# A change to a kernel

A Trainium2 kernel in raw Bass. Each change is traced through the code before it is run; then its result is given, and at the end why.

## The inputs

From the reference program:

~~~python
D_MODEL = 1024
BATCH = 1
SEQ = 128
DEPTH = 1
DEC_BATCH = 1
DEC_SEQ = 512
PAST_LEN = 128
GRID_W = 64
HR = 4
DK_R = 128
DV_R = 128
RET_CHUNK = 64
HG = 4
DK_G = 64
DV_G = 128
GATE_RANK = 16
GLA_TAU = 16.0
GLA_CHUNK = 16
MIX_W = HR * DV_R + HG * DV_G
IN_SIZES = (HR * DK_R, HR * DK_R, HR * DV_R, HR * DV_R,
            HG * DK_G, HG * DK_G, HG * DV_G, HG * DV_G,
            GATE_RANK, GATE_RANK)
IN_COLS = sum(IN_SIZES)
N_GROUPS = 4
EXPERTS_PER_GROUP = 8
N_EXPERTS = N_GROUPS * EXPERTS_PER_GROUP
TOP_K_INNER = 2
D_EXPERT = 256
ROPE_BASE = 10000.0
EPS = 1e-6
kernel_name = 'hybrid_retention_gla_hmoe_diffusion_step'
~~~

The reference program's inputs, by name, type and shape:

~~~text
x_prompt: float32 [1, 128, 1024]
x_sample: float32 [1, 512, 1024]
state_ret_fwd: float32 [1, 1, 4, 128, 128]
state_ret_bwd: float32 [1, 1, 4, 128, 128]
state_gla_fwd: float32 [1, 1, 4, 64, 128]
state_gla_bwd: float32 [1, 1, 4, 64, 128]
c: float32 [1, 1024]
c_ctx: float32 [1024]
w_ada: float32 [1, 1024, 6144]
b_ada: float32 [1, 6144]
norm1_w: float32 [1, 1024]
w_in: float32 [1, 1024, 3616]
ret_decay_fwd: float32 [1, 4]
ret_decay_bwd: float32 [1, 4]
ret_norm_w: float32 [1, 512]
gla_gate_w_fwd: float32 [1, 16, 256]
gla_gate_b_fwd: float32 [1, 256]
gla_gate_w_bwd: float32 [1, 16, 256]
gla_gate_b_bwd: float32 [1, 256]
gla_norm_w: float32 [1, 512]
w_out: float32 [1, 1024, 1024]
norm2_w: float32 [1, 1024]
router_group_w: float32 [1, 1024, 4]
router_group_b: float32 [1, 4]
router_expert_w: float32 [1, 1024, 32]
router_expert_b: float32 [1, 32]
expert_w_gate: float32 [1, 32, 1024, 256]
expert_w_up: float32 [1, 32, 1024, 256]
expert_w_down: float32 [1, 32, 256, 1024]
final_norm_w: float32 [1024]
~~~

## The kernel

This version passes the check below. Parts that the changes do not touch are left out, as marked.

~~~python
from contextlib import ExitStack
import concourse.bass as bass
from concourse import mybir
P = 128
D = 1024
KC = D // P
N_LAT = 512
N_CTX = 128
T = N_LAT + N_CTX
TILES = T // P
CTX = TILES - 1
LT = N_LAT // P
HEADS = 4
# ... lines 14 to 18 left out
EPG = NE // NG
# ... lines 20 to 26 left out
ITEM = 256
# ... lines 28 to 34 left out
IN_ITEMS = [("gq", 2048, 256), ("gk", 2304, 256), ("glr", 3584, 32),
# ... lines 36 to 42 left out
C_TRI = C_ONES + P
C_IOTA = C_TRI + P
C_TOK = C_IOTA + 64 + 9
C_GAT = C_TOK + TILES
C_SCA = C_GAT + 2 * TILES
# ... lines 48 to 54 stand in the diff
I32 = mybir.dt.int32
U32 = mybir.dt.uint32
ALU = mybir.AluOpType
ACT = mybir.ActivationFunctionType
AX = mybir.AxisListType.X
class Steps:
    def __init__(self, sem, order):
        self.sem, self.order, self.n = sem, list(order), 0
    def done(self, ins, key):
        assert self.order[self.n] == key, (self.order[self.n], key)
        self.n += 1
        ins.then_inc(self.sem, 1)
    def wait(self, eng, key):
        eng.wait_ge(self.sem, self.order.index(key) + 1)
def rots_after(i, c):
    seq = [(i, c) for i in range(3, 7) for c in range(2)] + [(7, 0)]
    return seq[seq.index((i, c)) - 1] if (i, c) in seq[1:] else None
def rest_after(i):
    return [0, 1] if i == 0 else [i + 1]
# ... lines 74 to 87 stand in the diff
                jobs.append(("rot", *rots_after(i, 0)))
            jobs += [("v", i, t) for t in range(TILES)]
        else:
            for c in range(max(1, w // P)):
                jobs += [("p", i, c, "lat"), ("p", i, c, "ctx")]
                if rots_after(i, c) is not None:
                    jobs.append(("rot", *rots_after(i, c)))
        if name == "glr":
            jobs += [("z", d, g, part) for d in range(2) for g in range(2) for part in ("lat", "ctx")]
# ... lines 97 to 121 left out
def build(nc, inp, outs):
    (x_prompt, x_sample, srf, srb, sgf, sgb, c_in, c_ctx, w_ada, b_ada, norm1_w, w_in, rdf, rdb,
     ret_norm_w, ggwf, ggbf, ggwb, ggbb, gla_norm_w, w_out, norm2_w, rgw, rgb, rew, reb,
     ewg, ewu, ewd, final_w, consts, rconsts) = inp
# ... lines 126 to 130 left out
    with ExitStack() as ctx:
        def sb(name, shape, dt=F32):
            return ctx.enter_context(nc.sbuf_tensor(name, shape, dt))
        def sem(name):
            return ctx.enter_context(nc.semaphore(name))
# ... lines 136 to 140 left out
        X = sb("x_rows", [P, TILES, D])
        H = sb("h_cols", [P, KC * T])
        Q = sb("qkv_gates", [P, 3 * KC * T])
        G = sb("attention", [P, 5 * 4 * T])
        ident = sb("ident", [P, P])
# ... lines 146 to 161 left out
        S = sb("small", [P, 1000])
        at = [0]
        def small(*shape):
            n = 1
            for v in shape:
                n *= v
            ap = S[:, at[0]:at[0] + n]
            at[0] += n
            if len(shape) == 2:
                ap = ap.rearrange("p (a b) -> p a b", a=shape[0])
            if len(shape) == 3:
                ap = ap.rearrange("p (a b c) -> p a b c", a=shape[0], b=shape[1])
            return ap
# ... lines 175 to 178 left out
        masks = [tail[:, P + 2 * N_LAT + n * P:P + 2 * N_LAT + (n + 1) * P] for n in range(7)]
        glrT = tail[0:2 * RANK, 2048:2048 + T]
        wgate = tail[0:2 * RANK, 2688:3200].rearrange("p (d n) -> p d n", d=2)
# ... lines 182 to 188 stand in the diff
        cmask = tail[:, 3072:3584].rearrange("p (h t) -> p h t", h=HEADS)
        hT = H[:, :].rearrange("p (k t) -> p k t", k=KC)
        rqk = Q[:, 0:KC * T].rearrange("p (a h t) -> p a h t", a=2, h=HEADS)
        vv = Q[:, KC * T:2 * KC * T].rearrange("p (t c) -> p t c", t=TILES)
        gates = Q[:, 2 * KC * T:3 * KC * T].rearrange("p (h t) -> p h t", h=2 * HEADS)
        xn = Q[:, 2 * KC * T:3 * KC * T].rearrange("p (t c) -> p t c", t=TILES)
# ... lines 195 to 233 left out
        yb = [G[:, 3 * D + n * 512:3 * D + (n + 1) * 512] for n in range(2)]
        sil = [G[:, D + n * P:D + (n + 1) * P] for n in range(2)]
        hid = [G[:, D + (2 + n) * P:D + (3 + n) * P] for n in range(2)]
        hidT = [G[:, D + (4 + n) * P:D + (5 + n) * P].rearrange("p (j s) -> p j s", j=FC) for n in range(2)]
        yp = [[Q[:, (2 * t + k) * D:(2 * t + k + 1) * D] for k in range(2)] for t in range(TILES)]
        yo = [W[:, t * D:(t + 1) * D] for t in range(TILES)]
# ... lines 240 to 246 stand in the diff
        lg = small(2, HEADS)
        gbias = small(2, 2)
        nw = small(2 * HEADS)
        tot, dec = small(4, TILES), small(4, TILES)
        wcol = small(2, HEADS)
        power = small(TILES)
        ones_c = small(32)
        marks = small(len(BLOCKS_OUT))
        st1, st2, st3 = small(4), small(4), small(4)
# ... lines 256 to 259 left out
        bank = [ctx.enter_context(nc.psum_tensor(f"bank{n}", [P, 512], F32)) for n in range(8)]
        mod_ps = bank[7]
        filled = [sem(f"bank{n}_filled") for n in range(NB1)]
        drained = [sem(f"bank{n}_drained") for n in range(NB1)]
        def where(job):
            n = job_at[job]
            return n % NB1, n // NB1
        def bk(job):
            return bank[where(job)[0]]
        def is_filled(eng, job):
            b, turn = where(job)
            eng.wait_ge(filled[b], turn + 1)
        def is_drained(eng, job):
            b, turn = where(job)
            eng.wait_ge(drained[b], turn + 1)
        def drains(ins, job):
# ... lines 276 to 282 stand in the diff
        s_x2 = [sem(f"x{t}_again") for t in range(TILES)]
        s_modw, s_sums, s_modr = sem("mod_written"), sem("mod_sums_written"), sem("mod_sums_landed")
        s_gs0, s_rc, s_rs0 = sem("gla_states_landed"), sem("strip_inputs_landed"), sem("ret_states_landed")
        s_mrow = sem("mod_rows_landed")
        s_out, s_gout = sem("ret_states_written"), sem("gla_states_written")
        s_bc, s_rt, s_fin = sem("norm2_rows_landed"), sem("router_landed"), sem("final_rows_landed")
# ... lines 289 to 297 stand in the diff
                act_order += [("mrow", SUMS_READ[i])]
            if IN_ITEMS[i][0] == "glr":
                dve_order += ["zb", "cum"]
            if IN_ITEMS[i][0] in ("rq", "rk"):
                pool_order += [("cos", i, c) for c in range(2)]
            if 7 <= i < 7 + HEADS:
                act_order += [("strip", i - 7, d) for d in range(2)]
                pool_order += [("sel", i - 7, d) for d in range(2)]
# ... lines 306 to 318 left out
        for job, block in plan_outputs():
# ... lines 320 to 343 left out
        dve = Steps(sem("vector_steps"), dve_order)
        act = Steps(sem("scalar_steps"), act_order)
        pool_s = Steps(sem("gpsimd_steps"), pool_order)
        pool_done = pool_s.done
        def w_src(n):
            load, slot = LOADS[n], ring[n % RING]
            if load[0] == "ada":
                _, m, i = load
                return (w_ada[0].rearrange("(p k) c -> p k c", k=KC)[:, 2 * i:2 * i + 2, m * D:(m + 1) * D],
                        slot.rearrange("p (k c) -> p k c", k=2))
            if load[0] == "rest":
                c0 = 2 * D + load[1] * ITEM
# ... lines 356 to 362 stand in the diff
        def load_used(eng, n):
            load = LOADS[n]
            if load[0] == "ada":
                _, m, i = load
# ... lines 367 to 373 stand in the diff
                name, _, w = IN_ITEMS[load[1]]
                is_filled(eng, ("v", load[1], CTX) if name in ("gv", "rv") else ("p", load[1], max(1, w // P) - 1, "ctx"))
            else:
                is_filled(eng, ("mix", CTX, load[1]))
        def load_ready(eng, n):
            eng.wait_ge(landed[n % RING], 16 * (n // RING + 1))
        gu_landed = [sem(f"gate_up_weights{n}_landed") for n in range(4)]
        dn_landed = [sem(f"down_weights{n}_landed") for n in range(4)]
        xg_landed = [sem(f"tokens{n}_landed") for n in range(4)]
        xg_turned, xte_ready, gu_filled = sem("tokens_turned"), sem("tokens_ready"), sem("gate_up_filled")
        sil_ready, hid_ready, y_filled = sem("silu_ready"), sem("hidden_ready"), sem("expert_done")
        hid_turned, hidT_ready, y_ready = sem("hidden_turned"), sem("hidden_turned_ready"), sem("expert_rows_ready")
        ys_written = [sem(f"expert_rows_written{n}") for n in range(2)]
        ov_gu_landed, ov_dn_landed = sem("overflow_gate_up_landed"), sem("overflow_down_landed")
        idxc_set, sidxc_set = sem("slot_tokens_set"), sem("slot_rows_set")
        turns_begun, gathers_begun, scatters_begun = sem("turns_begun"), sem("gathers_begun"), sem("scatters_begun")
        yp_landed = [[sem(f"pick{k}_rows{n}_landed") for k in range(2)] for n in range(TILES)]
        y1_scaled, x3_ready, ss3_ready, yo_ready = sem("first_picks_weighted"), sem("x3_ready"), sem("ss3_ready"), sem("final_ready")
        ms3_ready, rs3_ready = sem("final_squares_ready"), sem("final_roots_ready")
        yo_ready_pool = sem("final_ready_gpsimd")
        yo_scaled, yo_written = sem("final_scaled"), sem("final_written")
        block = ctx.enter_context(nc.Block())
        @block.sync
        def _(sp):
# ... lines 398 to 417 left out
            dve.wait(sp, "modr")
            for cond in range(2):
                sp.dma_start(mod_dram[cond:cond + 1, 2 * D:6 * D].rearrange("a (c n) -> (a c) n", n=P),
                               modr[cond * 32:(cond + 1) * 32, :]).then_inc(s_modw, 16)
# ... lines 422 to 427 left out
            sp.dma_start(G[:, rk0:rk0 + C_END - C_ONES], consts[:, C_ONES:C_END]).then_inc(s_rt, 16)
# ... lines 429 to 432 left out
            is_drained(sp, ("T", "r", HEADS - 1))
# ... lines 434 to 477 left out
        def _(pool):
            chain = [0]
            def link(ins):
# ... lines 481 to 489 stand in the diff
                for d, v in enumerate((ret_norm_w, gla_norm_w)):
                    pool.dma_start(nw[:, 4 * d:4 * d + 4], v[0].rearrange("(h p) -> p h", p=P)).then_inc(s_cols, 16)
            for d, v in enumerate((rdf, rdb)):
                pool.dma_start(lg[:, d, :], v[0:1, :].partition_broadcast(P)).then_inc(s_cols, 16)
            link(nc.gpsimd.memset(wgate, 0.0))
            for d, v in enumerate((ggwf, ggwb)):
# ... lines 496 to 499 left out
            for cond in range(2):
                r0 = cond * 32
                pool.dma_start(brow[r0:r0 + 32, :], b_ada[0, 2 * D:6 * D].rearrange("(c n) -> c n", n=P)).then_inc(s_mrow, 16)
                pool.dma_start(wrow[r0 + 16:r0 + 24, :], norm2_w[0].rearrange("(c n) -> c n", n=P)).then_inc(s_mrow, 16)
# ... lines 504 to 511 stand in the diff
                h = LEVELS[n]
                nb = T // (2 * h)
# ... lines 514 to 516 left out
                ref = [v[0][:, :, :, 0, h - 1:h].to_broadcast(shape), v[1][:, :, :, 1, 0:1].to_broadcast(shape)]
# ... lines 518 to 526 left out
            for i, (name, _, w) in enumerate(IN_ITEMS):
                if name in ("rq", "rk"):
                    for c in range(2):
                        a, h = ("rq", "rk").index(name), 2 * ((i - 3) % 2) + c
                        n = 2 * (i - 3) + c
                        is_drained(pool, ("p", i, c, "lat"))
# ... lines 533 to 614 left out
            for t in range(TILES):
                pool.wait_ge(ms3_ready, t + 1)
                nc.gpsimd.tensor_tensor(rstd[:, t:t + 1], rstd[:, t:t + 1], power[:, 0:1], ALU.pow).then_inc(rs3_ready, 1)
# ... lines 618 to 621 left out
        def _(sc):
# ... lines 623 to 628 left out
            for cond, v in enumerate((c_in[0], c_ctx)):
                sc.dma_start(cT[:, cond, :], v.rearrange("(p k) -> p k", k=KC)).then_inc(s_cond, 16)
            sc.dma_start(ident[:, :], consts[:, C_IDENT:C_IDENT + P]).then_inc(s_ident, 16)
# ... lines 632 to 657 stand in the diff
            def query_tables(h):
                if h == 0:
                    dve.wait(sc, "qkB")
                else:
                    pool_s.wait(sc, ("qd", h - 1))
                link(f(qtab[0], tft[0], ACT.Exp, scale=lg[:, 0, h:h + 1]))
                act.done(f(qtab[1], tft[1], ACT.Exp, scale=lg[:, 1, h:h + 1]), ("qtab", h))
            def read_sums(q):
                sc.wait_ge(mod_summed, 4 * q + 4)
# ... lines 667 to 673 left out
            for i, (name, _, w) in enumerate(IN_ITEMS):
                if i in SUMS_READ:
                    read_sums(SUMS_READ[i])
                if name in ("gv", "rv"):
                    off = (512 if name == "gv" else 0) + ITEM * ((i - 7) % 2)
                    for t in range(TILES):
                        is_filled(sc, ("v", i, t))
                        drains(f(vv[:, t, off:off + ITEM], bk(("v", i, t))[:, 0:ITEM], ACT.Copy), ("v", i, t))
                else:
                    for c in range(max(1, w // P)):
                        n = 2 * (i - 3) + c
                        for part, lo, hi in (("lat", 0, N_LAT), ("ctx", N_LAT, T)):
# ... lines 686 to 688 left out
                            if name == "gq":
                                drains(f(gqk[:, 0, c, lo:hi], src, ACT.Copy, scale=GLA_DK ** -0.5), job)
                            elif name == "gk":
                                drains(f(gqk[:, 1, c, lo:hi], src, ACT.Copy), job)
                            elif name == "glr":
                                drains(f(glrT[:, lo:hi], src[0:2 * RANK, :], ACT.Copy), job)
                            elif name in ("rq", "rk"):
                                a, h = ("rq", "rk").index(name), 2 * ((i - 3) % 2) + c
# ... lines 697 to 703 stand in the diff
                                        is_filled(sc, ("rot", *j))
                                    drains(f(raw[n % 2], src, ACT.Copy, scale=s), job)
                                else:
                                    drains(f(rqk[:, a, h, lo:hi], src, ACT.Copy, scale=s), job)
                            else:
                                h = 2 * ((i - 11) % 2) + c + (4 if name == "gr" else 0)
                                if i == 11 and c == 0 and part == "lat":
                                    is_drained(sc, ("rot", 6, 1))
                                    dve.wait(sc, ("strip", HEADS - 1))
                                drains(f(gates[:, h, lo:hi], src, ACT.Silu), job)
# ... lines 714 to 728 left out
                if 0 <= n < NL:
                    pool_s.wait(sc, ("sub", n))
                    act.done(f(lx_f, lx_f, ACT.Exp, scale=1.0 / 16.0), ("exp", n))
                if i == CARRY_AFTER:
                    link(f(dec, tot, ACT.Exp, scale=1.0 / 16.0))
                    pool_s.wait(sc, "subF")
                    link(f(lx[:, 1], lx[:, 1], ACT.Exp, scale=1.0 / 16.0))
                    act.done(f(lx[:, 0], cum[:, 0], ACT.Exp, scale=1.0 / 16.0), "expF")
                    pool_s.wait(sc, "subB")
                    link(f(lx[:, 0], lx[:, 0], ACT.Exp, scale=1.0 / 16.0))
                    act.done(f(lx[:, 1], cum[:, 1], ACT.Exp, scale=1.0 / 16.0), "expB")
                if i == CARRY_AFTER + 1:
                    for d in range(2):
                        for g in range(2):
                            job = ("kT", d, g)
                            is_filled(sc, job)
                            drains(f(kTok[:, 4 * d:4 * d + 4, g, :], bk(job)[:, :].rearrange("p (n c) -> p n c", n=4),
                                     ACT.Copy), job)
                    query_tables(0)
                    for d in range(2):
                        for h in range(HEADS):
                            ins = f(wcol[:, d, h:h + 1], ccol[:, C_POS - C_IOTA + 1 - d:C_POS - C_IOTA + 2 - d], ACT.Exp,
                                    scale=lg[:, d, h:h + 1])
                    act.done(ins, "wcol")
            for d, v in enumerate((new_gf, new_gb)):
                is_drained(sc, ("gu", d, 0))
                sc.dma_start(v[0, 0].rearrange("(g a) d e -> (a d) g e", a=2), gsout[:, d]).then_inc(s_gout, 16)
            for job, b in plan_outputs():
# ... lines 757 to 760 left out
                if job[0] == "o":
                    if b[0] == "r" and b[1] != "ctx" and b[1] < HEADS - 1:
                        query_tables(b[1] + 1)
                    if b == ("r", HEADS - 1):
                        dve.wait(sc, ("rm", HEADS - 1))
                        pool_s.wait(sc, ("qd", HEADS - 1))
                        for t in range(TILES):
                            sc.dma_start(X[:, t, :], xs[t * P:(t + 1) * P, :] if t < LT else x_prompt[0]).then_inc(s_x2[t], 16)
# ... lines 769 to 777 left out
                if job[0] == "rst":
                    d = job[1]
                    is_filled(sc, job)
                    drains(f(rsout[:, d], bk(job)[:, :].rearrange("p (h e) -> p h e", h=HEADS), ACT.Copy), job)
                    is_drained(sc, job)
                    sc.dma_start((new_rf, new_rb)[d][0, 0].rearrange("h d e -> d h e"), rsout[:, d]).then_inc(s_out, 16)
            for t in range(TILES):
# ... lines 785 to 790 left out
                for half in range(2):
# ... lines 792 to 795 left out
                    drains(f(hnT[:, 4 * half:4 * half + 4, :], bk(job)[:, :].rearrange("p (k t) -> p k t", k=4), ACT.Copy), job)
            dve.wait(sc, "diffs")
            act.done(f(rdiff, rdiff, ACT.Exp), "rexp")
            def turned_tokens(e, n, free):
# ... lines 800 to 802 left out
                f(xte[n], bank[n][:, :].rearrange("p (k s) -> p k s", k=KC), ACT.Copy).then_inc(xte_ready, 1)
# ... lines 804 to 829 left out
            for t in range(max(TILES + 2, POOL_TILES + 4)):
                if t < TILES:
                    sc.wait_ge(yp_landed[t][0], 16)
                    f(yp[t][0], yp[t][0], ACT.Copy, scale=pickw[:, 0, t:t + 1]).then_inc(y1_scaled, 1)
                if 2 <= t < TILES + 2:
                    sc.wait_ge(x3_ready, t - 1)
                    f(yo[t - 2], X[:, t - 2, :], ACT.Square, accum_out=ss[:, t - 2:t - 1]).then_inc(ss3_ready, 1)
                if 4 <= t < POOL_TILES + 4:
                    sc.wait_ge(rs3_ready, t - 3)
                    f(yo[t - 4], X[:, t - 4, :], ACT.Copy, scale=rstd[:, t - 4:t - 3]).then_inc(yo_scaled, 1)
        @block.vector
        def _(dv):
# ... lines 842 to 844 left out
                ins.then_inc(dve_chain, 1)
                dv.wait_ge(dve_chain, chain[0])
# ... lines 847 to 880 stand in the diff
                        job = ("lev", n, m, a)
                        is_filled(dv, job)
                        w = 2 * (t1 - t0) * P
                        src = bk(job)[:, 0:w].rearrange("p (t g q) -> p t g q", g=2, q=P)
                        dst = att[:, t0:t1, a::2, :]
                        if n == 0:
                            drains(v.tensor_copy(dst, src), job)
                        else:
                            mask = masks[n - 1].bitcast(U32).unsqueeze(1).unsqueeze(1).to_broadcast([P, t1 - t0, 2, P])
                            if (m, a) == (0, 0):
                                is_drained(dv, ("lev", n - 1, 2, 1))
                            drains(v.copy_predicated(dst, mask, src), job)
            def combine(r):
                n = LOADS.index(("rest", r))
                load_ready(dv, n)
                if r >= 2:
                    dv.wait_ge(mod_summed, r - 1)
# ... lines 898 to 911 left out
            for i, (name, _, w) in enumerate(IN_ITEMS):
                if name == "glr":
                    dv.wait_ge(s_cols, 16 * 6)
                    for d in range(2):
                        for g in range(2):
                            for part, lo, hi in (("lat", 0, N_LAT), ("ctx", N_LAT, T)):
# ... lines 918 to 920 left out
                                drains(ins, job)
                    is_drained(dv, ("z", 1, 1, "ctx"))
                    dve.done(v.memset(st3[:, 2:3], 0.0), "zb")
                    act.wait(dv, "softplus")
# ... lines 925 to 934 left out
                if rots_after(i, 0) is not None or i in (3, 4, 5, 6):
                    for c in range(2):
# ... lines 937 to 943 left out
                        pool_s.wait(dv, ("cos", *j))
                        drains(v.tensor_tensor(rqk[:, a, h, 0:N_LAT], rqk[:, a, h, 0:N_LAT], rsin, ALU.add), job)
                        is_drained(dv, job)
                if 7 <= i < 7 + HEADS:
                    h = i - 7
                    pool_s.wait(dv, ("sel", h, 1))
# ... lines 950 to 1028 left out
            for job, b in plan_outputs():
# ... lines 1030 to 1061 left out
                elif job[0] == "rs":
                    _, h, s = job
# ... lines 1064 to 1130 left out
            m2, i2, _ = first_max(es2, EPG)
# ... lines 1132 to 1240 left out
            def mean_squares(t):
                dv.wait_ge(ss3_ready, t + 1)
                mean_square(rstd[:, t:t + 1], ss[:, t:t + 1], D).then_inc(ms3_ready, 1)
            def final_rows(t):
                dv.wait_ge(rs3_ready, t + 1)
                v.scalar_tensor_tensor(yo[t], X[:, t, :], rstd[:, t:t + 1], fnb, ALU.mult, ALU.mult).then_inc(yo_ready, 1)
            for t in range(TILES):
# ... lines 1248 to 1252 left out
                v.tensor_tensor(X[:, t, :], X[:, t, :], y2, ALU.add).then_inc(x3_ready, 1)
# ... lines 1254 to 1259 left out
        def _(te):
            order = [0]
            def starts(job):
                assert JOBS[order[0]] == job, (JOBS[order[0]], job)
                order[0] += 1
                b, turn = where(job)
                if turn:
                    te.wait_ge(drained[b], turn)
                return bank[b]
            def fills(ins, job):
                ins.then_inc(filled[where(job)[0]], 1)
            mm, tr = nc.tensor.matmul, nc.tensor.transpose
            def keep_warm(n):
# ... lines 1273 to 1305 stand in the diff
                    for c in range(2):
                        j = 2 * a + c
# ... lines 1308 to 1327 stand in the diff
                if (i, c) == (3, 0):
# ... lines 1329 to 1337 stand in the diff
                wt = ring[n % RING][:, 0:KC * w].rearrange("p (k c) -> p k c", k=KC)
                if name in ("gv", "rv"):
                    if rots_after(i, 0) is not None:
                        rotate(*rots_after(i, 0))
                    for t in range(TILES):
                        ps = starts(("v", i, t))
                        for k in range(KC):
                            ins = mm(ps[:, 0:ITEM], hT[:, k, t * P:(t + 1) * P], wt[:, k, :], start=(k == 0), stop=(k == KC - 1))
                        fills(ins, ("v", i, t))
                else:
                    for c in range(max(1, w // P)):
                        m = min(P, w)
# ... lines 1350 to 1355 stand in the diff
                        if rots_after(i, c) is not None:
                            rotate(*rots_after(i, c))
                for r in sums_after(i):
                    other_modulations(r)
                if name == "glr":
                    te.wait_ge(s_gate, 32)
                    is_drained(te, ("p", i, 0, "ctx"))
                    is_drained(te, ("p", i, 0, "lat"))
# ... lines 1364 to 1383 left out
                if i == CARRY_AFTER + 1:
# ... lines 1385 to 1393 left out
                    for n in range(4):
                        for d in range(2):
                            if n == 0:
                                is_drained(te, ("kT", d, 0))
                                is_drained(te, ("kT", d, 1))
# ... lines 1399 to 1407 left out
            for job, b in plan_outputs():
                if job == ("o", "g", 0):
                    other_modulations(rest_after(len(IN_ITEMS) - 1)[-1])
                if job == ("o", "g", 0):
                    te.wait_ge(s_gs0, 32)
                    for d in range(2):
                        is_drained(te, ("gu", d, 3))
# ... lines 1415 to 1449 left out
                elif job[0] == "rs":
                    _, h, s = job
# ... lines 1452 to 1582 left out
def host_constants():
# ... lines 1584 to 1587 left out
    half, quarter = P // 2, P // 4
# ... lines 1589 to 1607 left out
    c[:, C_IOTA:C_IOTA + 64] = np.arange(64)
    c[:, C_IOTA + 64:C_IOTA + 73] = SLOTS * np.arange(1, 10)
    c[:, C_TOK:C_TOK + TILES] = np.arange(P)[:, None] + P * np.arange(TILES)
    tok = c[:, C_TOK:C_TOK + TILES]
    for k in range(2):
        c[:, C_GAT + k * TILES:C_GAT + (k + 1) * TILES] = tok - NOWHERE
        c[:, C_SCA + k * TILES:C_SCA + (k + 1) * TILES] = 2 * (tok + k * T) - NOWHERE
# ... lines 1615 to 1620 stand in the diff
    rc[:, R_RELF:R_RELF + STRIP] = np.maximum(rel, 0)
    rc[:, R_RELB:R_RELB + STRIP] = np.maximum(-rel, 0)
    rc[:, R_TF:R_TF + N_LAT] = t + 1
    rc[:, R_TB:R_TB + N_LAT] = N_LAT - t
    return c, rc
_INS = ["x_prompt", "x_sample", "state_ret_fwd", "state_ret_bwd", "state_gla_fwd", "state_gla_bwd", "c", "c_ctx",
        "w_ada", "b_ada", "norm1_w", "w_in", "ret_decay_fwd", "ret_decay_bwd", "ret_norm_w", "gla_gate_w_fwd",
# ... lines 1628 to 1637 left out
    arrays, ins = {}, []
# ... lines 1639 to 1646 left out
~~~

## The check

Each version is built for the chip and then run in the instruction-level simulator with its race detector on. The run must end, and the outputs must be finite and agree with the reference within bounds. A version can fail by a data race, a semaphore race, a deadlock, NaN or inf, wrong values, a read of memory that it has not written, or a refusal by the build. The simulator fills memory that was never written with NaN and refuses most reads of bytes that still belong to an earlier tile.

## Change 1, to the kernel above

~~~diff
--- before.py
+++ after.py
@@ -48,7 +48,8 @@
 C_OUT = C_SCA + 2 * TILES
 C_POS = C_OUT + 1
 C_ONE = C_POS + 2
-C_END = C_ONE + 1
+C_SEL = C_ONE + 1
+C_END = C_SEL + 4
 R_RELF, R_RELB, R_TF, R_TB = 0, STRIP, 2 * STRIP, 2 * STRIP + N_LAT
 R_END = 2 * STRIP + 2 * N_LAT
 F32 = mybir.dt.float32
@@ -74,14 +75,20 @@
 def sums_after(i):
     return {0: [], 2: [], 3: [2], 4: [3], 5: [4, 5]}.get(i, rest_after(i - 1))
 SUMS_READ = {5: 0, 8: 1, 12: 2}
+def turn(t):
+    return [("xT", t, half) for half in range(2)]
+def chunk(m, i):
+    return [("ada", m, i)]
+START = chunk(0, 0) + chunk(0, 1) + chunk(0, 2) + chunk(0, 3) + turn(0) + chunk(1, 0) + turn(1) + [("mT", 0)]
+START += turn(2) + chunk(1, 1) + turn(3) + chunk(1, 2) + turn(4) + chunk(1, 3) + [("mT", 1)]
 def plan_loads():
     loads = [("ada", m, i) for m in range(2) for i in range(4)]
     for i in range(len(IN_ITEMS)):
         loads += [("in", i)] + [("rest", r) for r in rest_after(i)]
     return loads + [("out", n) for n in range(D // ITEM)]
 def plan_banks():
-    jobs = [("mr", n) for n in range(4)] + [("xT", 0), ("xT", 1), ("mT",)]
-    jobs += [("xT", k) for k in range(2, KC)] + [("xTc", 0), ("xTc", 1)]
+    jobs = [("mr",), ("bT",)]
+    jobs += [job for job in START if job[0] != "ada"]
     for i, (name, _, w) in enumerate(IN_ITEMS):
         if name in ("gv", "rv"):
             if rots_after(i, 0) is not None:
@@ -182,7 +189,8 @@
         ones_s = tail[:, 3200:3328]
         mrow = tail[:, 2048:2560]
         sq = tail[:, 3584:4096].rearrange("p (a b) -> p a b", a=4)
-        first_mod_rows = G[0:2, 16 * T:16 * T + 2 * D]
+        first_mod_rows = [G[:, 16 * T + m * 512:16 * T + (m + 1) * 512] for m in range(2)]
+        diag = [G[:, t * P:(t + 1) * P] for t in range(TILES)]
         rstate = tail[:, 0:1024].rearrange("p (d h e) -> p d h e", d=2, h=HEADS)
         kdec = tail[:, 1024:2048].rearrange("p (d h e) -> p d h e", d=2, h=HEADS)
         rsout = tail[:, 2048:3072].rearrange("p (d h e) -> p d h e", d=2, h=HEADS)
@@ -240,7 +248,9 @@
         cT, cS = small(2, KC), small(2, KC)
         modr = small(P)
         brow, wrow = small(P), small(P)
-        bcol, n1col = small(2, KC), small(KC)
+        cS32 = small(KC, 32)
+        bn = small(3, KC)
+        bcol, n1col = bn[:, 0:2], bn[:, 2]
         mcol = small(2 * 2, KC)
         ccol = small(C_END - C_IOTA)
         ss, rstd = small(TILES), small(TILES)
@@ -276,7 +286,7 @@
             ins.then_inc(drained[where(job)[0]], 1)
         landed = [sem(f"ring{n}_landed") for n in range(RING)]
         ada_used = sem("ada_used")
-        mod_summed = sem("mod_summed")
+        mod_summed, scale_summed = sem("mod_summed"), sem("scale_summed")
         s_cond, s_ident, s_tail, s_cols, s_gate, s_row = (
             sem(n) for n in ("cond_landed", "ident_landed", "tables_landed", "columns_landed", "gate_landed", "rows_landed"))
         s_x = [sem(f"x{t}_landed") for t in range(TILES)]
@@ -289,9 +299,15 @@
         s_hnw = [sem(f"hn_written{n}") for n in range(2)]
         dve_chain, act_chain, pool_chain = sem("vector_chain"), sem("scalar_chain"), sem("gpsimd_chain")
         NL = len(LEVELS)
-        dve_order = ["ms0", "mcol", "hT"]
-        act_order = ["cS"] + [("ss", t) for t in range(TILES)] + [("xn", t) for t in range(TILES)] + ["lg", "softplus"]
-        pool_order = ["rs0"]
+        dve_order = []
+        for t in range(TILES):
+            dve_order += [("ms0", t), ("diag", t)]
+            if t == 2:
+                dve_order += ["mcol0"]
+        dve_order += ["mr1", "mcol"] + [("hT", k, part) for part in ("lat", "ctx") for k in range(0, KC, 2)]
+        act_order = ["cS", "cS32"] + [("ss", t) for t in range(TILES)]
+        act_order += [("hT", k, part) for part in ("lat", "ctx") for k in range(1, KC, 2)] + ["lg", "softplus"]
+        pool_order = ["cS32"] + [("rs0", t) for t in range(TILES)]
         for i in range(len(IN_ITEMS)):
             n = i - LEVEL_AFTER + 1
             if i in SUMS_READ:
@@ -356,7 +372,7 @@
                 return (w_ada[0, :, c0:c0 + ITEM].rearrange("(p k) c -> p k c", k=KC), slot.rearrange("p (k c) -> p k c", k=KC))
             if load[0] == "in":
                 _, c0, w = IN_ITEMS[load[1]]
-                return (w_in[0, :, c0:c0 + w].rearrange("(p k) c -> p k c", k=KC),
+                return (w_in[0, :, c0:c0 + w].rearrange("(k p) c -> p k c", k=KC),
                         slot[:, 0:KC * w].rearrange("p (k c) -> p k c", k=KC))
             return (w_out[0, :, load[1] * ITEM:(load[1] + 1) * ITEM].rearrange("(k p) c -> p k c", k=KC),
                     slot.rearrange("p (k c) -> p k c", k=KC))
@@ -367,7 +383,7 @@
                 if i < 3:
                     eng.wait_ge(ada_used, 3 * m + i + 1)
                 else:
-                    is_filled(eng, ("mr", 2 * m + 1))
+                    eng.wait_ge(filled[where(("mr",))[0]] if m == 0 else scale_summed, 1)
             elif load[0] == "rest":
                 dve.wait(eng, ("acc", load[1]))
             elif load[0] == "in":
@@ -481,9 +497,9 @@
                 chain[0] += 1
                 ins.then_inc(pool_chain, 1)
                 pool.wait_ge(pool_chain, chain[0])
-            for m in range(2):
-                pool.dma_start(bcol[:, m, :], b_ada[0, m * D:(m + 1) * D].rearrange("(p k) -> p k", k=KC)).then_inc(s_row, 16)
-            pool.dma_start(n1col, norm1_w[0].rearrange("(p k) -> p k", k=KC)).then_inc(s_row, 16)
+            pool_done(nc.gpsimd.memset(cS32, 0.0), "cS32")
+            pool.dma_start(modr[0:2 * KC, :], b_ada[0, 0:2 * D].rearrange("(k p) -> k p", p=P)).then_inc(s_row, 16)
+            pool.dma_start(modr[2 * KC:3 * KC, :], norm1_w[0].rearrange("(k p) -> k p", p=P)).then_inc(s_row, 16)
             with nc.allow_non_contiguous_dma(reason="small columns"):
                 for d, v in enumerate((ggbf, ggbb)):
                     pool.dma_start(gbias[:, d, :], v[0].rearrange("(g p) -> p g", p=P)).then_inc(s_cols, 16)
@@ -504,8 +520,9 @@
             def root(ap, key, rkey):
                 dve.wait(pool, key)
                 pool_done(nc.gpsimd.tensor_tensor(ap, ap, power[:, 0:ap.shape[1]], ALU.pow), rkey)
-            root(rstd, "ms0", "rs0")
-            is_filled(pool, ("xTc", 1))
+            for t in range(TILES):
+                root(rstd[:, t:t + 1], ("ms0", t), ("rs0", t))
+            is_filled(pool, ("xT", CTX, 1))
             for n, (dst, c0) in enumerate(((rel[0], R_RELF), (rel[1], R_RELB), (tft[0], R_TF), (tft[1], R_TB))):
                 pool.dma_start(dst, rconsts[:, c0:c0 + dst.shape[1]]).then_inc(s_rc, 16)
             def level_exponents(n):
@@ -632,26 +649,33 @@
             xs = x_sample.rearrange("a t d -> (a t) d")
             for t in range(TILES):
                 sc.dma_start(X[:, t, :], xs[t * P:(t + 1) * P, :] if t < LT else x_prompt[0]).then_inc(s_x[t], 16)
-            sc.dma_start(ccol, consts[:, C_IOTA:C_END]).then_inc(s_ident, 16)
+                if t == 0:
+                    sc.dma_start(ccol, consts[:, C_IOTA:C_END]).then_inc(s_ident, 16)
             sc.wait_ge(s_cond, 32)
             act.done(f(cS, cT, ACT.Silu), "cS")
+            pool_s.wait(sc, "cS32")
+            act.wait(sc, "cS")
+            act.done(f(cS32[:, :, 0:2].rearrange("p k a -> p a k"), cS, ACT.Copy), "cS32")
+            def turned_half(t):
+                job = ("xT", t, 0)
+                is_filled(sc, job)
+                drains(f(hT[:, 0:4, t * P:(t + 1) * P], bk(job)[:, :].rearrange("p (k t) -> p k t", k=4), ACT.Copy), job)
             for t in range(TILES):
                 sc.wait_ge(s_x[t], 16)
                 act.done(f(xn[:, t, :], X[:, t, :], ACT.Square, accum_out=ss[:, t:t + 1]), ("ss", t))
-            pool_s.wait(sc, "rs0")
-            for t in range(TILES):
-                act.done(f(xn[:, t, :].rearrange("p (k j) -> p k j", k=KC), X[:, t, :].rearrange("p (j k) -> p k j", k=KC),
-                           ACT.Copy, scale=rstd[:, t:t + 1]), ("xn", t))
-            for n in (0, 2):
-                is_filled(sc, ("mr", n))
-                drains(f(first_mod_rows[:, n * 512:(n + 1) * 512], bk(("mr", n))[0:2, :], ACT.Copy), ("mr", n))
+                if t:
+                    turned_half(t - 1)
+            turned_half(CTX)
             sc.dma_start(tail[:, 0:2048], consts[:, C_ROT:C_ONES]).then_inc(s_tail, 16)
             sc.dma_start(ones_s, consts[:, C_ONES:C_ONES + P]).then_inc(s_tail, 16)
+            for t in range(TILES):
+                is_drained(sc, ("xT", t, 0))
+                is_drained(sc, ("xT", t, 1))
             dve.wait(sc, "mcol")
-            for k in range(1, KC, 2):
-                is_filled(sc, ("xT", k))
-                drains(f(hT[:, k, 0:N_LAT], bk(("xT", k))[:, :], ACT.Identity, scale=mcol[:, 2, k:k + 1],
-                         bias=mcol[:, 0, k:k + 1]), ("xT", k))
+            for a, (part, lo, hi) in enumerate((("lat", 0, N_LAT), ("ctx", N_LAT, T))):
+                for k in range(1, KC, 2):
+                    act.done(f(hT[:, k, lo:hi], hT[:, k, lo:hi], ACT.Identity, scale=mcol[:, 2 + a, k:k + 1],
+                               bias=mcol[:, a, k:k + 1]), ("hT", k, part))
             sc.wait_ge(s_cols, 16 * 6)
             link(f(lg, lg, ACT.Exp))
             act.done(f(lg, lg, ACT.Copy, scale=-1.0), "lg")
@@ -697,7 +721,7 @@
                                 s = float(P) ** -0.5 if a else 1.0
                                 if part == "lat":
                                     if n == 0:
-                                        is_filled(sc, ("xTc", 1))
+                                        is_filled(sc, ("xT", CTX, 1))
                                     if n >= 2:
                                         j = (3 + (n - 2) // 2, (n - 2) % 2)
                                         pool_s.wait(sc, ("cos", *j))
@@ -847,34 +871,50 @@
             v = nc.vector
             def mean_square(out, total, n):
                 return v.tensor_scalar(out, total, 1.0 / n, EPS, ALU.mult, ALU.add)
-            act.wait(dv, ("ss", CTX))
-            dve.done(mean_square(rstd, ss, D), "ms0")
-            for n in (1, 3):
-                is_filled(dv, ("mr", n))
-                drains(v.tensor_copy(first_mod_rows[:, n * 512:(n + 1) * 512], bk(("mr", n))[0:2, :]), ("mr", n))
-            dv.wait_ge(s_row, 16 * 3)
+            dv.wait_ge(s_row, 16 * 2)
+            is_filled(dv, ("bT",))
+            drains(v.tensor_copy(bn.rearrange("p m k -> p (m k)"), bk(("bT",))[:, 0:3 * KC]), ("bT",))
             dv.wait_ge(s_ident, 32)
-            is_filled(dv, ("mT",))
-            drains(v.tensor_tensor(mcol.rearrange("p (m a) k -> p m a k", m=2),
-                                   bk(("mT",))[:, 0:32].rearrange("p (m k a) -> p m a k", m=2, a=2),
-                                   bcol.unsqueeze(2).to_broadcast([P, 2, 2, KC]), ALU.add), ("mT",))
-            is_drained(dv, ("mT",))
+            def turned_half(t):
+                job = ("xT", t, 1)
+                is_filled(dv, job)
+                drains(v.tensor_copy(hT[:, 4:KC, t * P:(t + 1) * P], bk(job)[:, :].rearrange("p (k t) -> p k t", k=4)), job)
+            def modulation(m):
+                job = ("mT", m)
+                is_filled(dv, job)
+                ins = v.tensor_tensor(mcol[:, 2 * m:2 * m + 2], bk(job)[:, 0:2 * KC].rearrange("p (k a) -> p a k", a=2),
+                                      bcol[:, m:m + 1].to_broadcast([P, 2, KC]), ALU.add)
+                drains(ins, job)
+            for t in range(TILES):
+                act.wait(dv, ("ss", t))
+                dve.done(mean_square(rstd[:, t:t + 1], ss[:, t:t + 1], D), ("ms0", t))
+                if t:
+                    turned_half(t - 1)
+                pool_s.wait(dv, ("rs0", t))
+                dve.done(v.tensor_scalar(diag[t], ident[:, :], rstd[:, t:t + 1], None, ALU.mult), ("diag", t))
+                if t == 0:
+                    is_drained(dv, ("bT",))
+                if t == 1:
+                    is_filled(dv, ("mr",))
+                    drains(v.tensor_copy(first_mod_rows[0], bk(("mr",))[:, :]), ("mr",))
+                if t == 2:
+                    modulation(0)
+                    dve.done(v.memset(st3[:, 0:1], 0.0), "mcol0")
+            turned_half(CTX)
+            dv.wait_ge(scale_summed, 1)
+            dve.done(v.tensor_copy(first_mod_rows[1], mod_ps[:, :]), "mr1")
+            modulation(1)
+            is_drained(dv, ("mT", 1))
             dve.done(v.scalar_tensor_tensor(mcol[:, 2:4], mcol[:, 2:4], 1.0, n1col.unsqueeze(1).to_broadcast([P, 2, KC]),
                                             ALU.add, ALU.mult), "mcol")
             dve.wait(dv, "mcol")
-            for k in range(0, KC, 2):
-                job = ("xT", k)
-                is_filled(dv, job)
-                drains(v.tensor_scalar(hT[:, k, 0:N_LAT], bk(job)[:, :], mcol[:, 2, k:k + 1], mcol[:, 0, k:k + 1],
-                                       ALU.mult, ALU.add), job)
-            for half in range(2):
-                job = ("xTc", half)
-                is_filled(dv, job)
-                for k in range(4 * half, 4 * half + 4):
-                    ins = v.tensor_scalar(hT[:, k, N_LAT:T], bk(job)[:, (k % 4) * P:(k % 4 + 1) * P],
-                                          mcol[:, 3, k:k + 1], mcol[:, 1, k:k + 1], ALU.mult, ALU.add)
-                drains(ins, job)
-            dve.done(v.memset(st3[:, 1:2], 0.0), "hT")
+            for t in range(TILES):
+                is_drained(dv, ("xT", t, 0))
+                is_drained(dv, ("xT", t, 1))
+            for a, (part, lo, hi) in enumerate((("lat", 0, N_LAT), ("ctx", N_LAT, T))):
+                for k in range(0, KC, 2):
+                    dve.done(v.tensor_scalar(hT[:, k, lo:hi], hT[:, k, lo:hi], mcol[:, 2 + a, k:k + 1], mcol[:, a, k:k + 1],
+                                             ALU.mult, ALU.add), ("hT", k, part))
             def level_scores(n):
                 for m, (t0, t1) in enumerate(LEV_TILES):
                     for a in range(2):
@@ -1273,33 +1313,53 @@
                 for _ in range(n):
                     mm(mod_ps[:, :].rearrange("p (a c) -> p a c", a=4), ident[:, :], ident[:, :].unsqueeze(1).to_broadcast([P, 4, P]),
                        start=True, stop=True)
-            act.wait(te, "cS")
-            mr = [starts(("mr", n)) for n in range(4)]
-            for m in range(2):
-                for i in range(4):
+            mr = [starts(("mr",)), mod_ps]
+            te.wait_ge(s_ident, 32)
+            te.wait_ge(s_row, 16 * 2)
+            ps = starts(("bT",))
+            fills(tr(ps[:, 0:3 * KC], modr[0:3 * KC, :], ident[0:3 * KC, 0:3 * KC]), ("bT",))
+            act.wait(te, "cS32")
+            for job in START:
+                if job[0] == "ada":
+                    _, m, i = job
                     te.wait_ge(landed[i], 16 * m + 16)
                     w = ring[i].rearrange("p (k c) -> p k c", k=2)
                     for half in range(2):
                         for kk in range(2):
-                            ins = mm(mr[2 * m + half][0:2, :], cS[:, :, 2 * i + kk], w[:, kk, half * 512:(half + 1) * 512],
-                                     start=(i == kk == 0), stop=(i == 3 and kk == 1))
-                        if i == 3:
-                            fills(ins, ("mr", 2 * m + half))
+                            j = 2 * half + kk
+                            ins = mm(mr[m][32 * j:32 * j + 32, :], cS32[:, 2 * i + kk, :], w[:, kk, half * 512:(half + 1) * 512],
+                                     start=(i == 0), stop=(i == 3))
                     if i < 3:
                         ins.then_inc(ada_used, 1)
-            def turn_modulations():
-                for n in range(4):
-                    is_drained(te, ("mr", n))
-                ps = starts(("mT",))
-                for m in range(2):
+                    elif m == 0:
+                        fills(ins, ("mr",))
+                    else:
+                        ins.then_inc(scale_summed, 1)
+                elif job[0] == "xT":
+                    _, t, half = job
+                    if half == 0:
+                        dve.wait(te, ("diag", t))
+                    ps = starts(job)
+                    for k in range(4):
+                        kk = 4 * half + k
+                        ins = mm(ps[:, k * P:(k + 1) * P], X[:, t, kk * P:(kk + 1) * P], diag[t], start=True, stop=True)
+                    fills(ins, job)
+                else:
+                    m = job[1]
+                    if m == 0:
+                        is_drained(te, ("mr",))
+                    else:
+                        dve.wait(te, "mr1")
+                    ps = starts(job)
                     for k in range(KC):
-                        o = 2 * (m * KC + k)
-                        ins = tr(ps[:, o:o + 2], first_mod_rows[:, m * D + k:(m + 1) * D:KC], ident[0:2, 0:2])
-                fills(ins, ("mT",))
+                        o = C_SEL - C_IOTA + 2 * (k // 4)
+                        ins = mm(ps[:, 2 * k:2 * k + 2], first_mod_rows[m][:, (k % 4) * P:(k % 4 + 1) * P],
+                                 ccol[:, o:o + 2], start=True, stop=True)
+                    fills(ins, job)
             def other_modulations(r):
                 dve.wait(te, ("acc", r))
                 if r == 0:
-                    pool_s.wait(te, "rs0")
+                    pool_s.wait(te, ("rs0", CTX))
                 if r and r % 4 == 0:
                     act.wait(te, ("mrow", r // 4 - 1))
                 for a in range(2):
@@ -1308,20 +1368,6 @@
                         ins = mm(mod_ps[32 * j:32 * j + 32, (r % 4) * P:(r % 4 + 1) * P], ones_c,
                                  macc[r % 2][:, a, c * P:(c + 1) * P], start=True, stop=True)
                 ins.then_inc(mod_summed, 1)
-            te.wait_ge(s_ident, 32)
-            act.wait(te, ("xn", CTX))
-            for k in range(KC):
-                ps = starts(("xT", k))
-                for t in range(LT):
-                    ins = tr(ps[:, t * P:(t + 1) * P], xn[:, t, k * P:(k + 1) * P], ident[:, :])
-                fills(ins, ("xT", k))
-                if k == 1:
-                    turn_modulations()
-            for half in range(2):
-                ps = starts(("xTc", half))
-                for k in range(4 * half, 4 * half + 4):
-                    ins = tr(ps[:, (k % 4) * P:(k % 4 + 1) * P], xn[:, CTX, k * P:(k + 1) * P], ident[:, :])
-                fills(ins, ("xTc", half))
             def rotate(i, c):
                 job = ("rot", i, c)
                 is_drained(te, ("p", i, c, "lat"))
@@ -1329,9 +1375,8 @@
                     te.wait_ge(s_tail, 32)
                 ps = starts(job)
                 fills(mm(ps[:, :], rot_m, raw[(2 * (i - 3) + c) % 2], start=True, stop=True), job)
-            dve.wait(te, "hT")
-            for k in range(1, KC, 2):
-                is_drained(te, ("xT", k))
+            def columns_ready(k, part):
+                (act if k % 2 else dve).wait(te, ("hT", k, part))
             for i, (name, _, w) in enumerate(IN_ITEMS):
                 n = LOADS.index(("in", i))
                 load_ready(te, n)
@@ -1350,6 +1395,8 @@
                         for part, lo, hi in (("lat", 0, N_LAT), ("ctx", N_LAT, T)):
                             ps = starts(("p", i, c, part))
                             for k in range(KC):
+                                if (i, c) == (0, 0):
+                                    columns_ready(k, part)
                                 ins = mm(ps[0:m, 0:hi - lo], wt[:, k, c * m:(c + 1) * m], hT[:, k, lo:hi],
                                          start=(k == 0), stop=(k == KC - 1))
                             fills(ins, ("p", i, c, part))
@@ -1615,6 +1662,9 @@
     c[:, C_OUT] = NOWHERE + np.arange(P) // SLOTS
     c[:, C_POS] = np.arange(P)
     c[:, C_POS + 1] = P - 1 - np.arange(P)
+    for half in range(2):
+        for a in range(2):
+            c[:, C_SEL + 2 * half + a] = (np.arange(P) // 64 == half) & (np.arange(P) % 32 == a)
     c[:, C_ONE] = (np.arange(P) % 32) // 8 == 2
     rc = np.zeros((P, R_END), f)
     rel = (np.arange(STRIP)[None, :] - np.arange(P)[:, None] - (N_LAT - P)).astype(f)
~~~

### Trace

1. The diff, hunk by hunk.
 - Constants: `C_SEL` adds four columns and `C_END` grows by 4.
 - Plan: `START` lists ada chunks, `xT` and `mT` jobs. `plan_banks` now opens with `("mr",)` and `("bT",)`.
 - Views: `first_mod_rows` becomes two [128, 512] areas of G; `diag` is five [128, 128] areas of G.
 - Small area: `cS32` (256 columns) and `bn` (24, replacing 16 + 8).
 - Semaphores and orders: `scale_summed`; new vector, scalar and gpsimd step lists.
 - Loads: `w_in` is read as `(k p)`; the `load_used` wait for chunk 3 changes.
 - gpsimd: memset of `cS32`, two row DMAs into `modr`, five roots, and the wait on `("xT", CTX, 1)`.
 - scalar: `cS32` copy, `turned_half`, odd `hT` columns in place; `raw` now waits on `("xT", CTX, 1)`.
 - vector: `bn`, `diag`, `modulation`, `mr1`, even `hT` columns.
 - tensor: `bT`, four-strip ada matmuls, `xT` by diagonal, `mT` by selector, `columns_ready`.
 - Host: selector values.

2. Small area. Is there room in 1000 columns? `ccol` was 73+5+10+10+1+2+1 = 102 and is now 106. Printed allocations: cT, cS 32; modr 128; brow, wrow 256; cS32 256; bn 24; mcol 32; ccol 106; ss, rstd 10; lg 8; gbias 4; nw 8; tot, dec 40; wcol 8; power 5; ones_c 32; st1 to st3 12. That is 961, plus `marks`, whose length is not printed and is probably near 10. Any further allocation in lines 256 to 259 is left out. The printed sum fits; the rest stays a residual risk.

3. Banks. `mod_ps = bank[7]`, so `NB1` is taken as 7 (its line is left out). mr 0, bT 1, xT0 at 2 and 3, xT1 at 4 and 5, mT0 6; second turn: xT2 at 0 and 1, xT3 at 2 and 3, xT4 at 4 and 5, mT1 at 6. The tensor loop walks `START` in the same order as the plan, after mr and bT, so the assert in `starts` holds.

4. Ring. PE waits `landed[i], 16 * m + 16`: 16, then 32. For i<3 the refill waits `ada_used` at 3m+i+1; PE increments it in the order (0,0), (0,1), (0,2), (1,0), (1,1), (1,2), giving 1 to 6. Chunk (0,3) signals `filled[0]` to 1; chunk (1,3) signals `scale_summed`. Does the later xT2 fill of bank 0 let the first wait pass wrongly? It only raises `filled[0]` after value 1 was reached. Closed.

5. Ada sums. j = 2*half+kk, output `mr[m][32*j:32*j+32, :]`, with start at i=0 and stop at i=3. Could one strip's start destroy another's partial sum? The Trainium skill's PSUM page says the bits are cleared per bank and per written 32-partition quadrant, so four strips are independent. Each strip gets four matmuls, k=2i+kk. All 128 rows by 512 columns are written. The 30 unused columns of `cS32` are zero through the gpsimd memset, and ACT waits for `"cS32"` before its copy into columns 0:2. PE waits `act` `"cS32"`. So rows other than 32j and 32j+1 are zero, not NaN.

6. Selector. For k=5, m=0: o = `C_SEL - C_IOTA + 2`, rows with partition//64 == 1 and %32 == a, namely 64+a and 96+a, the two kk parts of half 1. Source columns 128:256 of that half are model columns 640:768 = 5*128+p. Output `ps[:, 10:12]` is read through `(k a) -> p a k`. The bias from `modr` rows k = b_ada[k*128+p], turned by bT, gives `bn[p, m, k]`; row 16+k gives norm1. The `w_in` view `(k p)` matches. `w_ada` and `cT` both stay `(p k)`, the contraction side. The values agree.

7. bT operands. Input `modr[0:24, :]`, identity 24x24, output [128, 24]. Two DMAs raise `s_row` to 32, the value both waiters use. `modr` is reused for the other modulation sums much later, behind vector steps that follow bT's drain.

8. Turning rows. out = X_block.T @ diag gives feature p by token, scaled by rstd of the token. Is X landed for PE? `diag` t follows `rs0` t, `ms0` t, `ss` t and `s_x[t]`. Four start=True matmuls in one bank cover disjoint columns; clearing bits does not clear data, so earlier columns survive. `ident` is covered by `dv.wait_ge(s_ident, 32)`; ccol and ident make exactly 32.

9. Deadlock, trips by hand.
 - t=0: ACT ss0, DVE ms0, gpsimd root, DVE diag0. PE finishes chunks 0,0 to 0,3, then xT0.
 - t=1: ACT ss1, then drains xT0 half 0. DVE ms0, drains half 1, diag1, then waits `("mr",)`, filled already.
 - PE chunk 1,0, xT1, then mT0 after DVE drained mr.
 - t=2: DVE drains xT1 half 1, makes diag2, then waits mT0, which PE issues before turn 2. No cycle.
 - xT2 needs drained[0] and [1] at 1 (mr, bT); xT3 needs xT0's drains; xT4 needs xT1's; mT1 needs mT0's drain by `modulation(0)` and `"mr1"`. `mr1` needs xT4 half 1 filled and `scale_summed`, both issued by PE before mT1. Closed.

10. Step lists. Vector: ms0, diag for 0 to 2, mcol0, 3 and 4, mr1, mcol, then lat k=0,2,4,6 and ctx likewise. The program emits the same. Scalar: cS, cS32, ss 0 to 4, odd k lat, odd k ctx, lg. Gpsimd: `cS32` is its first `pool_done`, then five roots. The asserts hold on the printed lines.

11. Same-engine dependencies. The Trainium skill's VectorE page warns that the drain does not make read-after-write safe. rstd is read by diag after the `rs0` wait. `bn` is read in `modulation(0)` after `is_drained(("bT",))` at t=0. mcol is adjusted after `is_drained(("mT", 1))`, bank 6 at 2, which also covers mT0, then `dve.wait(dv, "mcol")`. ACT: cS is waited before the cS32 copy.

12. In-place hT. ACT drained k 0:4 and DVE 4:8, but afterwards DVE rewrites even k and ACT odd k. Could ACT rewrite k=5 before DVE's drain lands? Both engines wait `is_drained` for all ten jobs: bank 2 at 1 for xT0 and 2 for xT3, for example. Each k is then touched by one engine only. PE waits `columns_ready(k, part)` for all k of both parts at item (0, 0); later items follow in PE order.

13. Bank 7. DVE reads `mod_ps` for `mr1`; PE's next write is `other_modulations(0)` after `dve.wait(te, ("acc", r))`, a later vector step. DVE waited `scale_summed`, attached to the last matmul of chunk (1,3), and matmuls complete in order. No collision.

14. Overlays. The gpsimd table DMAs and `raw` writes wait for xT CTX half 1, after which neither PE's `xT` matmuls nor the opening Square activations (`ss`) touch X or `xn`. G: 11264 of 12800 columns at most. Other G views in lines 195 to 233 are left out; the printed later writers follow PE's projection, which comes after its diag and mod-row reads. `rk0` plus 362 columns rests on a left-out line.

15. Weighing. No fault is found on the printed lines. The riskiest access is the in-place hT rewrite across engines, closed by the `is_drained` waits on both halves of every tile. The small area's 1000 columns and hidden uses of the removed keys are the remaining doubts. The forecast is a pass.

Verdict before the run: it passes the check (chance of passing: 80 in 100).

### Result

The version passed the check. It also gave the right result on a Trainium2 chip.

## Why change 1 passed

A near version failed with a data race:

~~~text
PsumBankConflict: PSUM bank conflict (core 0): Activation READ(bank7) and the earlier DVE READ(bank7) both use PSUM bank 7, partitions 0-31, and nothing orders them: the earlier instruction is DVE instruction #20 and engine Activation is only synchronized with DVE instructions through #18.
Prior Instruction I-1335 : DVE TensorCopy wait:S[scale_summed]>=1 out=[dt.float32@attention_set+11008:[[12800, 128], [1, 256]]] in=[dt.float32@bank7_set+256:[[512, 128], [1, 256]]]  update:S[vector_steps]++1
[cut]
~~~

From that version to this one:

~~~diff
--- before.py
+++ after.py
@@ -307,5 +307,5 @@
         dve_order += ["mr1", "mcol"] + [("hT", k, part) for part in ("lat", "ctx") for k in range(0, KC, 2)]
         act_order = ["cS", "cS32"] + [("ss", t) for t in range(TILES)]
-        act_order += ["mr1"] + [("hT", k, part) for part in ("lat", "ctx") for k in range(1, KC, 2)] + ["lg", "softplus"]
+        act_order += [("hT", k, part) for part in ("lat", "ctx") for k in range(1, KC, 2)] + ["lg", "softplus"]
         pool_order = ["cS32"] + [("rs0", t) for t in range(TILES)]
         for i in range(len(IN_ITEMS)):
@@ -667,6 +667,4 @@
                     turned_half(t - 1)
             turned_half(CTX)
-            sc.wait_ge(scale_summed, 1)
-            act.done(f(first_mod_rows[1][:, 0:256], mod_ps[:, 0:256], ACT.Copy), "mr1")
             sc.dma_start(tail[:, 0:2048], consts[:, C_ROT:C_ONES]).then_inc(s_tail, 16)
             sc.dma_start(ones_s, consts[:, C_ONES:C_ONES + P]).then_inc(s_tail, 16)
@@ -905,5 +903,5 @@
             turned_half(CTX)
             dv.wait_ge(scale_summed, 1)
-            dve.done(v.tensor_copy(first_mod_rows[1][:, 256:512], mod_ps[:, 256:512]), "mr1")
+            dve.done(v.tensor_copy(first_mod_rows[1], mod_ps[:, :]), "mr1")
             modulation(1)
             is_drained(dv, ("mT", 1))
@@ -1352,8 +1350,7 @@
                         is_drained(te, ("mr",))
                     else:
-                        act.wait(te, "mr1")
                         dve.wait(te, "mr1")
                     ps = starts(job)
-                    for k in (0, 1, 4, 5, 2, 3, 6, 7):
+                    for k in range(KC):
                         o = C_SEL - C_IOTA + 2 * (k // 4)
                         ins = mm(ps[:, 2 * k:2 * k + 2], first_mod_rows[m][:, (k % 4) * P:(k % 4 + 1) * P],
~~~

The easiest break was bank 7, `mod_ps`. Once the scale sums are complete, this version gives them one reader: the vector engine waits `scale_summed` at 1 and runs `v.tensor_copy(first_mod_rows[1], mod_ps[:, :])`.

The near version split that copy. ACT took columns 0:256 and the vector engine 256:512, each after the same wait on `scale_summed`, with nothing ordering the two. Its message names the vector read: the destination offset is 11008 = 10240 + 512 + 256 and the source is bank7+256. The ACT instruction is cut from the message; it is likely the `mod_ps[:, 0:256]` copy.

Disjoint columns do not help. The Trainium skill's PSUM page says two different engines on one bank and 32-partition quadrant collide, reads against reads included, and it measured this on trn2. That page and the message agree. The near version on a chip: not run.

The rest of the bank's hand-over holds too. PE waits `dve.wait(te, "mr1")` before `mT` 1, hence before any later `other_modulations`. ACT's printed later use, `read_sums`, waits `mod_summed`, which PE raises only after that.

The trace in hindsight. The forecast was right. Step 13 came nearest to the deciding place: it treated bank 7, but only as the vector read against PE's writes. It never asked whether ACT also reads the bank then, which is the near version's fault. Its order rested on `("acc", r)`; `dve.wait(te, "mr1")` is the plainer printed closure. Its "PE's next write" also assumes no `keep_warm` call in the left-out lines. Step 15 ranked the in-place `hT` rewrite as riskiest; step 12 closes that soundly.

Steps 2, 3 and 14 leaned on left-out lines: further small allocations, `NB1` as 7, the other views of G and `rk0`. The pass settles that the small area fits and that these overlays raise no fault in the simulator. The recounted sums 961, 362 and 11264 hold.

To carry over. When a change moves or splits the draining of a PSUM bank, list every engine that reads the bank as well as those that write it: two engines reading one bank and quadrant need an order between them even at disjoint columns.
